# A change to a kernel

A Trainium2 kernel in Tile. Each change is traced through the code before it is run; then its result is given, and at the end why.

## The inputs

From the reference program:

~~~python
D_MODEL = 1024
BATCH = 1
SEQ = 1024
DEPTH = 1
DEC_BATCH = 1
DEC_SEQ = 32
PAST_LEN = 2048
CHUNK = 64
N_META = 16
D_CONV = 512
CONV_WIDTH = 31
N_HEADS = 8
N_KV_HEADS = 2
HEAD_DIM = 64
D_ATTN = N_HEADS * HEAD_DIM
D_KV = N_KV_HEADS * HEAD_DIM
WINDOW = 128
WIN_CHUNKS = WINDOW // CHUNK
N_BUCKETS = 32
MAX_DISTANCE = 256
D_FF = 2816
FFN_CONV_WIDTH = 3
D_IN = 2 * D_CONV + D_ATTN + 2 * D_KV
EPS = 1e-6
NEG_INF = -1e30
kernel_name = 'hymba_conformer_swa_sink_stream_step'
_drawn_inputs = setup_inputs
def setup_inputs(seed: int = 0) -> dict:
    key = jax.random.key(seed)
    ks = jax.random.split(key, 24)
    def nrm(k, shape, s):
        return jax.random.normal(k, shape, jnp.float32) * s
    win = min(WINDOW, PAST_LEN)
    return {
        'x_prompt': nrm(ks[0], (BATCH, SEQ, D_MODEL), 1.0),
        'x_sample': nrm(ks[1], (DEC_BATCH, DEC_SEQ, D_MODEL), 1.0),
        'cache_k_meta': nrm(ks[2], (DEPTH, DEC_BATCH, N_META, N_KV_HEADS, HEAD_DIM), 1.0),
        'cache_v_meta': nrm(ks[3], (DEPTH, DEC_BATCH, N_META, N_KV_HEADS, HEAD_DIM), 1.0),
        'cache_k_win': nrm(ks[4], (DEPTH, DEC_BATCH, win, N_KV_HEADS, HEAD_DIM), 1.0),
        'cache_v_win': nrm(ks[5], (DEPTH, DEC_BATCH, win, N_KV_HEADS, HEAD_DIM), 1.0),
        'state_conv_a': nrm(ks[6], (DEPTH, DEC_BATCH, CONV_WIDTH - 1, D_CONV), 0.5),
        'state_conv_ffn': nrm(ks[7], (DEPTH, DEC_BATCH, FFN_CONV_WIDTH - 1, D_FF), 0.5),
        'meta_tokens': nrm(ks[8], (N_META, D_MODEL), 1.0),
        'rel_bias_table': nrm(ks[9], (N_BUCKETS, N_HEADS), 0.5),
        'norm_mix': 1.0 + nrm(ks[10], (DEPTH, D_MODEL), 0.05),
        'w_in': nrm(ks[11], (DEPTH, D_MODEL, D_IN), D_MODEL ** -0.5),
        'conv_dw_w': nrm(ks[12], (DEPTH, CONV_WIDTH, D_CONV), CONV_WIDTH ** -0.5),
        'conv_dw_b': nrm(ks[13], (DEPTH, D_CONV), 0.01),
        'conv_ln_g': 1.0 + nrm(ks[14], (DEPTH, D_CONV), 0.05),
        'conv_ln_b': nrm(ks[15], (DEPTH, D_CONV), 0.01),
        'attn_sinks': nrm(ks[16], (DEPTH, N_HEADS), 1.0),
        'w_out': nrm(ks[17], (DEPTH, D_CONV + D_ATTN, D_MODEL), (D_CONV + D_ATTN) ** -0.5),
        'norm_ffn': 1.0 + nrm(ks[18], (DEPTH, D_MODEL), 0.05),
        'w_up': nrm(ks[19], (DEPTH, D_MODEL, 2 * D_FF), D_MODEL ** -0.5),
        'ffn_dw_w': nrm(ks[20], (DEPTH, FFN_CONV_WIDTH, D_FF), FFN_CONV_WIDTH ** -0.5),
        'ffn_dw_b': nrm(ks[21], (DEPTH, D_FF), 0.01),
        'w_down': nrm(ks[22], (DEPTH, D_FF, D_MODEL), D_FF ** -0.5),
        'norm_final': 1.0 + nrm(ks[23], (D_MODEL,), 0.05),
    }
def setup_inputs(seed=0):
    import zlib
    import numpy as np
    out = dict(_drawn_inputs(seed))
    spreads = {}
    factors = {'conv_dw_b': 6.566, 'conv_ln_b': 8.0, 'attn_sinks': 8.0, 'ffn_dw_b': 8.0}
    for name, (base, spread) in spreads.items():
        noise = np.random.default_rng([zlib.crc32(name.encode()), seed]).standard_normal(out[name].shape)
        drawn = base * np.exp(spread * noise) if base else spread * noise
        out[name] = jnp.asarray(drawn.astype(out[name].dtype))
    for name, factor in factors.items():
        out[name] = (out[name] * factor).astype(out[name].dtype)
    return out
~~~

## The kernel

This version passes the check below. Parts that the changes do not touch are left out, as marked.

~~~python
import math
import numpy as np
import concourse.bacc as bacc
import concourse.bass as bass
import concourse.tile as tile
from concourse import mybir
from concourse.bass_utils import run_bass_kernel_spmd
F32 = mybir.dt.float32
F32R = mybir.dt.float32r
AF = mybir.ActivationFunctionType
ALU = mybir.AluOpType
PSUM = bass.MemoryType.PSUM
DRAM = bass.MemoryType.DRAM
P = 128
D = 1024
KD = D // P
NMETA = 16
SEQ = 1024
NPR = NMETA + SEQ
NS = 32
T = NPR + NS
CHUNK = 64
NCH = SEQ // CHUNK
DCONV = 512
NCV = DCONV // P
CW = 31
DFF = 2816
NF = DFF // P
GF = 2
NG = NF // GF
FW = 3
NB = 32
LINE = 384
REL0 = 271
EPS = 1e-6
HD = 64
TB = ((0, 336), (336, 384), (720, 352))
H0 = NMETA - 4
OB = ((H0, 336 - H0), (336, 384), (720, 352))
YB = ((NMETA, 320), (336, 384), (720, 352))
EXTW = CW - 1 + NPR + CW - 1 + NS
ACCW = EXTW - (CW - 1)
SOFF = NPR + CW - 1
AW = (336 - H0, 384, ACCW - 720)
NPB = 8
TGS = [3.0, 3.0, 1000.0, 1000.0]
TGW = [3.0, 5.0, 6.5, 3.5, 1000.0, 1000.0, 5.0, 1000.0, 1000.0, 1000.0, 3.5, 3.5, 1000.0, 1000.0, 1000.0, 1000.0, 1000.0, 1000.0, 3.0, 3.0, 1000.0, 1000.0, 1000.0, 1000.0, 1000.0, 1000.0, 7.0, 3.5, 3.5, 3.5]
TA = [2.01, 2.74, 5.63, 6.64, 4.22, 3.28, 2.42, 2.68, 2.08, 1.57, 2.08, 2.08, 3.18, 1.41, 2.1, 0.85, 4.71, 3.21, 5.98, 2.57]
TH = 5.9
WAYS = 2
BS = ((1, 0), (1, 1), (2, 0), (2, 1))
PF = 7
START = (((0, 0), (1, 0)), ((0, 1),), ((0, 2),), ((1, 1),), ((1, 2),))
WRM = 18
FS = 1
ENDS = ((1, 0, 384), (2, 0, 352), (0, 0, 192), (0, 192, 128))
LNW = (4, 3, 9, 6, 11, 3, 11)
RS = (3, 4, 36)
WOC = (0, 2, 1, 3)
WLD = True
MANUAL = {mybir.EngineType.PE, mybir.EngineType.Activation}
MANEND = MANUAL | {mybir.EngineType.DVE}
SCA = [1, 3, 3, 3, 1, 1, 3, 2, 3, 3, 3, 1, 2, 3, 0, 1, 1, 3, 2, 2]
LN0 = 14
LNS = 21
FILL = [4, 6, 6, 2, 3, 3, 6, 1, 3, 3, 1, 4, 5, 0, 3, 6, 0, 3, 0, 3]
ORDER = [2, 3, 8, 9, 4, 5, 10, 11, 12, 13, 6, 7]
SEGS = (((0, 1, 2),), ((0, 1, 2),), ((0, 1, 2),), ((0,), (1,), (2,)))
CSD = ['12', '00']
AH = (1, 2, 1, 3, 5, 4, 5)
AG = (('00', '02'), ('h',), ('l',), ('10',), ('12',))
AT = (1, 8)
AT2 = 13
AFE = (0, 3, 18, 19)
GXW = FW - 1 + NPR + FW - 1 + NS
GOW = GXW - (FW - 1)
GS = NPR + FW - 1
MW = NMETA + 1
SEG = 3 * CHUNK
SCW = SEG + MW
KW = SEQ + MW * (-(-SEQ // SEG))
NPRE = 10
PNS = (266, 264)
PAT = (H0, H0 + 2 * 266)
TAT = (0, 266)
CHUNKS = ((0, 8), (8, 16), (16, 22))
NSUM = 1
RM = ((17, 23, 38), (33, 39, 43), (41, 46, 53))
VR = 16
BW = SEG + 2 * NMETA
SSW = 128 + NS + NMETA + 1
def _offsets(sizes):
    out, at = {}, 0
    for name, n in sizes:
        out[name] = (at, n)
        at += n
    return out, at
PRM, NPRM = _offsets([("g1", KD), ("g2", KD), ("g3", KD), ("cw", NCV * CW), ("cb", NCV), ("lg", NCV),
                      ("lb", NCV), ("fw", NF * FW), ("fb", NF), ("fst", NF * (FW - 1))])
def build():
    nc = bacc.Bacc("TRN2", target_bir_lowering=False, num_devices=1)
    def din(name, *shape):
        return nc.dram_tensor(name, shape, F32, kind="ExternalInput").ap()
    def dout(name, *shape):
        return nc.dram_tensor(name, shape, F32, kind="ExternalOutput").ap()
# ... lines 106 to 119 left out
    vmeta = din("vmeta", NMETA, P)
    yT = dout("yT", P, KD, T - NMETA)
    kmp = dout("kmp", P, NMETA)
    vmp = dout("vmp", P, NMETA)
# ... lines 124 to 130 left out
    with tile.TileContext(nc, schedule_with_timeline_sim=True) as tc:
        with tc.tile_pool(name="cons", bufs=1) as cp, tc.tile_pool(name="wp", bufs=2) as wp, \
                tc.tile_pool(name="xp", bufs=1) as xp, tc.tile_pool(name="dr", bufs=1, space=DRAM) as dp:
            body(nc, tc, cp, wp, xp, dp, locals())
    return nc
def body(nc, tc, cp, wp, xp, dp, io):
# ... lines 137 to 140 left out
    def pool(name, side):
        cm = tc.tile_pool(name=name, bufs=1, side=side, reuse_waits="tile")
        return cm, cm.__enter__()
    def close(cm):
        cm.__exit__(None, None, None)
    def new(pl, name, *shape, dt=F32):
        return pl.tile([P, *shape], dt, tag=name, name=name)
    prm = cp.tile([P, NPRM], F32, tag="prm", name="prm")
    ident = cp.tile([P, P], F32, tag="ident", name="ident")
    ones = cp.tile([P, P], F32, tag="ones", name="ones")
    stat = cp.tile([P, 48], F32, tag="stat", name="stat")
    stout = cp.tile([P, NF, 4], F32, tag="stout", name="stout")
    def pcol(name, i):
        o, _ = PRM[name]
        return prm[:, o + i:o + i + 1]
    nc.vector.memset(ones, 1.0)
    nc.vector.memset(stat, 1.0)
    mhalf = cp.tile([P, 3], F32, tag="mhalf", name="mhalf")
    nc.vector.memset(mhalf, -0.5)
    rbt = new(xp, "rb", T)
    rb = [rbt[:, t0:t0 + n] for t0, n in TB]
    cH, ph = pool("h", "right")
    HI, LO = [None] * 3, [None] * 3
    for z, name, b in ((HI, "hi", 0), (HI, "hi", 2), (LO, "lo", 2), (HI, "hi", 1), (LO, "lo", 1), (LO, "lo", 0)):
# ... lines 165 to 169 left out
    def flat(v):
        return v.rearrange("p a b -> p (a b)")
    def wload(src, dma_lo=False, dst=None):
        raw = wp.tile([P, 1024], F32, tag="raw", name="raw")
        nc.sync.dma_start(raw, src)
        hi, lo = dst or (wp.tile([P, 1024], F32R, tag="whi", name="whi"),
                         wp.tile([P, 1024], F32R, tag="wlo", name="wlo"))
        nc.scalar.copy(hi, raw)
        if dma_lo:
            nc.scalar.activation(lo, raw, AF.Copy, scale=-1.0)
            nc.gpsimd.dma_start(lo, raw, accum_op=ALU.add)
        else:
            nc.vector.tensor_tensor(out=lo, in0=raw, in1=hi.bitcast(F32), op=ALU.subtract)
        return hi, lo
    def wraw(src):
        raw = wp.tile([P, 1024], F32, tag="raw", name="raw")
        nc.sync.dma_start(raw, src)
        return raw
    def wsplit(raw, dst=None, dve=False):
        hi, lo = dst or (wp.tile([P, 1024], F32R, tag="whi", name="whi"),
                         wp.tile([P, 1024], F32R, tag="wlo", name="wlo"))
        nc.scalar.copy(hi, raw)
        if dve:
            nc.vector.tensor_tensor(out=lo, in0=raw, in1=hi.bitcast(F32), op=ALU.subtract)
        else:
            nc.scalar.activation(lo, raw, AF.Copy, scale=-1.0)
            nc.gpsimd.dma_start(lo, raw, accum_op=ALU.add)
        return hi, lo
    def split(hi, lo, src):
        nc.scalar.copy(hi, src)
        nc.vector.tensor_tensor(out=lo, in0=src, in1=hi.bitcast(F32), op=ALU.subtract)
    def mm3(ps, ks, whi, wlo, xhi, xlo, first=True, last=True):
        n = len(ks)
        for i, k in enumerate(ks):
            nc.tensor.matmul(ps, whi(k), xhi(k), start=first and i == 0, stop=False)
            nc.tensor.matmul(ps, whi(k), xlo(k), start=False, stop=False)
            nc.tensor.matmul(ps, wlo(k), xhi(k), start=False, stop=last and i == n - 1)
    def rms_steps(sums, c, div, R):
        parts = sums if isinstance(sums, list) else [sums]
        n = parts[0].shape[-1]
        subs = (0, P, n - P) if n > 2 * P else (0, n - P) if n > P else (0,)
        ss = R[:, 400:400 + len(subs)]
        v, t, r = (stat[:, c + 3 * i:c + 3 * i + len(subs)] for i in range(3))
        for i, at in enumerate(subs):
            for j, z in enumerate(parts):
                nc.tensor.matmul(ss[:, i:i + 1], z[:, at:at + P], ones[:, 0:1], start=j == 0, stop=j == len(parts) - 1)
        nc.vector.tensor_scalar(out=v, in0=ss, scalar1=1.0 / div, scalar2=EPS, op0=ALU.mult, op1=ALU.add)
        nc.gpsimd.tensor_tensor(out=r, in0=v, in1=mhalf[:, :len(subs)], op=ALU.pow)
        nc.vector.scalar_tensor_tensor(out=t, in0=r, scalar=-0.5, in1=r, op0=ALU.mult, op1=ALU.mult)
        nc.vector.tensor_tensor(out=t, in0=t, in1=v, op=ALU.mult)
        nc.vector.scalar_tensor_tensor(out=r, in0=t, scalar=1.5, in1=r, op0=ALU.add, op1=ALU.mult)
        yield
        for i in range(len(subs)):
            nc.scalar.activation(diag[i], ident, AF.Copy, scale=r[:, i:i + 1])
        yield
        for i, at in enumerate(subs):
            nc.tensor.matmul(R[:, at:at + P], ones, diag[i], start=True, stop=True)
        yield R[:, :n]
    def sq_sum(x, sums, sq, k, eng=None):
        if k == 0:
            nc.scalar.activation(sums, x, AF.Square)
            return
        nc.scalar.activation(sq, x, AF.Square)
        (eng or nc.vector).tensor_tensor(out=sums, in0=sums, in1=sq, op=ALU.add)
    def gsplit(hi, lo, x, g):
        nc.scalar.activation(hi, x, AF.Copy, scale=g)
        nc.vector.scalar_tensor_tensor(out=lo, in0=x, scalar=g, in1=hi.bitcast(F32), op0=ALU.mult, op1=ALU.subtract)
    diag = [cp.tile([P, P], F32, tag=f"diag{i}", name=f"diag{i}") for i in range(3)]
    cPS = tc.tile_pool(name="psA", bufs=1, space=PSUM, reuse_waits="tile")
    pa = cPS.__enter__()
    spots = []
    def mmt():
        if spots:
            return pa.tile([P, 512], F32, tag=spots[-1], name=spots.pop())
        return pa.tile([P, 512], F32, tag="mm", name="mm", bufs=3)
    cD, pd = pool("d1", "left")
    X = [new(pd, f"xs{b}", KD, n) for b, (t0, n) in enumerate(TB)]
    warm = pa.tile([P, 512], F32, tag="s2", name="warm", bufs=2)
# ... lines 248 to 250 left out
    for b, (t0, n) in enumerate(TB):
        if b == 0:
            pre = [[wp.tile([P, 1024], F32 if t == "raw" else F32R, tag=t, name=t) for t in ("raw", "whi", "wlo")]
# ... lines 254 to 265 left out
        for k in range(KD):
            gsplit(HI[b][:, k, :], LO[b][:, k, :], X[b][:, k, :], pcol("g1", k))
    rms1 = []
    def rms_first(b, parts):
        rms = rms_steps(parts, b * 9, D, pa.tile([P, 512], F32, tag="s2", name="R", bufs=2))
        for _ in range(2):
            next(rms)
            yield
        nc.scalar.copy(rb[b], next(rms))
        ready.append(b)
        yield
    for b, (t0, n) in enumerate(TB):
        parts = [acc[:, p, t0:t0 + n] for p in (1, 0)[:NSUM]]
        for k in range(KD):
            sq = pd.tile([P, 384], F32, tag="sqs", name="sq", bufs=6)[:, :n]
            sq_sum(X[b][:, k, :], parts[k % NSUM], sq, k // NSUM)
        rms1.append(rms_first(b, parts))
    close(cD)
    cA, pc_ = pool("ca", "left")
    CA = new(pc_, "ca", 4, T)
# ... lines 286 to 289 left out
    qm = new(pd, "qm", 4, NMETA)
    nc.gpsimd.memset(qm, 0.0)
    kT = new(pd, "kT", KW)
    vT = glu[:, 3, 0:KW]
# ... lines 294 to 307 left out
    def conv_taps(p, a0, a1, b):
        e, a = glu[:, p, :], acc[:, p, a0:a1]
        def tap(k):
            if k == 0:
                nc.vector.tensor_scalar(out=a, in0=e[:, a0:a1], scalar1=pcol("cw", p * CW), scalar2=pcol("cb", p),
                                        op0=ALU.mult, op1=ALU.add)
            else:
                nc.vector.scalar_tensor_tensor(out=a, in0=e[:, a0 + k:a1 + k], scalar=pcol("cw", p * CW + k),
                                               in1=a, op0=ALU.mult, op1=ALU.add)
        tapq.append([b, a1 - a0, tap, 0, p])
    def taps(us, behind=None):
        spare[0] += us
        with tc.high_priority(offset=-1000000):
            while tapq and spare[0] > 0:
                spare[1] = (spare[1] + 1) % min(WAYS, len(tapq))
                ch = tapq[spare[1]]
                if behind:
# ... lines 325 to 334 left out
    def bias_setup():
# ... lines 336 to 342 left out
        line = pa.tile([P, 512], F32, tag="s2", name="line", bufs=2)
        nc.tensor.matmul(line[:8, :LINE], tabt, oht, start=True, stop=True)
        nc.scalar.copy(lsb[:8], line[:8, :LINE])
        ld = dp.tile([8, LINE], F32, tag="ld", name="ld")
        yield
        nc.sync.dma_start(ld, lsb[:8])
        def hankel(off, ap):
            return bass.AP(tensor=ld.tensor, offset=ld.offset + off, ap=ap)
        t2 = acc[:, 2, 0:4 * BW]
        braw = t2.rearrange("p (a b) -> p a b", a=4)
        for a in range(2):
            rs = slice(a * 64, a * 64 + 64)
            nc.sync.dma_start(braw[rs, :, 0:208], hankel(a * LINE + 64, [[1, 64], [2 * LINE, 4], [1, 208]]))
            nc.sync.dma_start(braw[rs, :, 208:BW], hankel(a * LINE, [[1, 64], [2 * LINE, 4], [1, NMETA]]))
# ... lines 357 to 360 left out
        def sink(off, ap):
            return bass.AP(tensor=d.snk.tensor, offset=d.snk.offset + off, ap=ap)
# ... lines 363 to 371 left out
        for h in range(2):
            nb = pa.tile([P, 512], F32, tag="s2", name="nb", bufs=2)
            nbv = nb[:, :2 * BW].rearrange("p (a b) -> p a b", a=2)
            nc.tensor.matmul(nb[:, :2 * BW], anti[0], t2[:, h * 2 * BW:h * 2 * BW + 2 * BW], start=True, stop=True)
            ts = slice(2 * h, 2 * h + 2)
            for i in range(3):
                m0 = i * CHUNK
# ... lines 379 to 385 left out
        sb = pa.tile([P, 512], F32, tag="s2", name="sb", bufs=2)
        nc.tensor.matmul(sb[:, :2 * SSW], anti[1], t3[:, :2 * SSW], start=True, stop=True)
        nc.scalar.copy(flat(bsm), sb[:, :2 * SSW])
        mb = pa.tile([P, 512], F32, tag="s2", name="mb", bufs=2)
        nc.tensor.matmul(mb[:, :16], anti[2], mraw, start=True, stop=True)
        nc.scalar.copy(bme[:, 0:16], mb[:, :16])
        for i in range(3):
            at = i * CHUNK + NMETA
            nc.vector.tensor_scalar(out=bt[i][:, :, at:at + 1], in0=skr[:, 0:4].unsqueeze(2), scalar1=-1.0,
                                    scalar2=None, op0=ALU.mult)
        nc.vector.tensor_scalar(out=bme[:, 16:17], in0=skr[:, 4:5], scalar1=-1.0, scalar2=None,
                                op0=ALU.mult)
    bias_steps = bias_setup()
    def glu_edges(p):
        nc.gpsimd.memset(glu[:, p, 0:CW - 1], 0.0)
        nc.gpsimd.dma_start(glu[:, p, CW - 1 + NPR:CW - 1 + NPR + CW - 1], d.cva[p])
    for p in (0, 1, 2):
        glu_edges(p)
    def pieces(b, base, soff, blocks=TB):
        t0, n = blocks[b]
        if b < 2:
            return [(0, n, base + t0)]
        return [(0, NPR - t0, base + t0), (NPR - t0, n, base + soff)]
    def kv_pieces(b):
        t0, n = TB[b]
        out = [(0, NMETA, 0)] if b == 0 else []
        f, e = max(t0 - NMETA, 0), min(t0 + n - NMETA, SEQ)
        while f < e:
            g = min(e, (f // SEG + 1) * SEG)
            out.append((f + NMETA - t0, g + NMETA - t0, f + MW * (f // SEG + 1)))
            f = g
        return out
    slot = [0]
    def in_mm(b, w, lead=0):
        n = TB[b][1] - lead
        hv, lv = (z.rearrange("p (a b) -> p a b", a=KD) for z in w)
        ps = mmt()[:, :n]
        for k in range(KD):
            mm3(ps, [k], lambda k: hv[:, k, :], lambda k: lv[:, k, :], lambda k: HI[b][:, k, lead:],
                lambda k: LO[b][:, k, lead:], k == 0, k == KD - 1)
            for g, at in zip(rms1, RM):
                if slot[0] in at:
                    next(g)
            slot[0] += 1
            yield ps
    def lead(c, b):
        return H0 if c >= 10 and b == 0 else 0
    def in_evac(c, b, ps):
        t0, n = TB[b]
# ... lines 435 to 461 left out
            def qput(dst, a, e, shape=None):
                i0, i1 = ps[:, a - lead(c, b):e - lead(c, b)], r[:, a:e]
                if shape:
                    i0, i1 = (z.rearrange("p (c i) -> p c i", i=shape) for z in (i0, i1))
                gate.append(nc.vector.scalar_tensor_tensor(out=dst, in0=i0, scalar=-0.125, in1=i1, op0=ALU.mult,
                                                           op1=ALU.mult))
# ... lines 468 to 475 left out
    def gate_all(p):
        for a, n in ((CW - 1, NPR), (CW - 1 + SOFF, NS)):
            nc.scalar.activation(glu[:, p, a:a + n], glu[:, p, a:a + n], AF.Sigmoid)
        for b in range(3):
            for lo_, hi_, o in pieces(b, CW - 1, SOFF):
                g = glu[:, p, o:o + hi_ - lo_]
                defer.append((g, rb[b][:, lo_:hi_]))
    def taps_of(p, b):
        for seg in SEGS[p]:
            if seg[-1] == b:
                conv_taps(p, OB[seg[0]][0], OB[b][0] + AW[b], seg[0])
        if b == 2:
            nc.sync.dma_start(d.cap[p], glu[:, p, NPR:NPR + CW - 1])
            nc.sync.dma_start(d.cas[p], glu[:, p, EXTW - CW + 1:EXTW])
    pend, ready = [], []
    defer, gate = [], []
    def undefer():
        while defer:
            g, rs = defer.pop(0)
            nc.vector.tensor_tensor(out=g, in0=g, in1=rs, op=ALU.mult)
    def flush():
        undefer()
        while pend and pend[0][1] in ready:
            c, b, ps = pend.pop(0)
            if c % 2:
                undefer()
            in_evac(c, b, ps)
            if c < 8 and c % 2:
                taps_of(c // 2, b)
            if c in (4, 6) and c in ORDER[NPRE:] and b == 2:
                gate_all(c // 2)
    def in_group(c, b, w, us=0.0):
        for ps in in_mm(b, w, lead(c, b)):
            pass
        flush()
        taps(us, gate[-1].ins if gate else None)
        pend.append((c, b, ps))
    def win(c):
        return d.win[c].rearrange("p a b -> p (a b)")
    def window(c):
        n = MW + CHUNK * min(c + 1, 3)
        if c < 2:
            return 0, n
        f = CHUNK * (c - 2)
        return f + MW * (f // SEG + (c % 3 != 2)), n
    def v_rows():
        vt = pa.tile([P, 512], F32, tag="s2", name="vt", bufs=2)
# ... lines 523 to 525 left out
        for dst, off, cs in ((va, 0, [[0]] + [range(i, min(i + 4, NCH)) for i in range(1, NCH, 4)]),
                             (vb, 128, [[1]] + [range(i, min(i + 4, NCH)) for i in range(2, NCH, 4)])):
            for cc in cs:
                vt = pa.tile([P, 512], F32, tag="s2", name="vt", bufs=2)
# ... lines 530 to 541 left out
        for ps in zip(*(in_mm(b, pre[c]) for c, b in step)):
# ... lines 543 to 552 left out
    def fetch():
        if wsrc:
            raws.append(wraw(wsrc.pop(0)))
    def take(dst=None, dve=False):
        return wsplit(raws.pop(0), dst, dve)
# ... lines 558 to 584 left out
        at = f + MW * (f // SEG + 1)
# ... lines 586 to 597 left out
    def softmax_a(scores):
        u0, s0 = units
        units[0] += len(scores)
        units[1] = (s0 + 1) % 3
        m = [sm[:, s0 * 12 + 4 * i:s0 * 12 + 4 * i + 4] for i in range(3)]
        qs_ = [pb[(u0 + i) % NPB][:, :S.shape[-1]] for i, (S, bias) in enumerate(scores)]
        for i, (S, bias) in enumerate(scores):
            last = nc.vector.tensor_tensor_reduce(out=qs_[i], in0=S, in1=bias, op0=ALU.add, op1=ALU.min, scale=1.0,
                                           scalar=3e38, accum_out=m[0][:, i:i + 1])
        m.append(last.ins)
        return qs_, m
    def softmax_exp(qs_, m, half):
        for i in range(2 * half, min(2 * half + 2, len(qs_))):
            nc.scalar.activation(qs_[i], qs_[i], AF.Exp, bias=m[0][:, i:i + 1], scale=-1.0,
                                 accum_out=m[1][:, i:i + 1])
    def softmax_b(qs_, m, sca):
        nu = len(qs_)
        nc.vector.reciprocal(m[2][:, 0:nu], m[1][:, 0:nu])
        for i, q in enumerate(qs_):
            if i < nu - sca:
                nc.vector.tensor_scalar(out=q, in0=q, scalar1=m[2][:, i:i + 1], scalar2=None, op0=ALU.mult)
            else:
                nc.scalar.activation(q, q, AF.Copy, scale=m[2][:, i:i + 1])
    def score_tile():
        return pa.tile([P, 2, 256], F32, tag="s2", name="S", bufs=2)
    def o_tile():
        return pa.tile([P, 512], F32, tag="o", name="o", bufs=1)
    pts = [pa.tile([P, 2, 256], F32, tag=f"pt{i}", name=f"pt{i}") for i in range(2)]
# ... lines 626 to 628 left out
        def __init__(self, c):
            self.c, self.tok = c, NMETA + c * CHUNK
            self.at, self.n = window(c)
            self.m = min(128, self.n)
            self.bt = bt[2 - c % 3]
        def scores(self):
            n = self.n
            S2 = [score_tile() for kv in range(2)]
            for j in range(2):
                for kv in range(2):
                    ks = slice(kv * 64, kv * 64 + 64)
                    q = qp[ks, j, self.c].rearrange("p a i -> p (a i)")
                    nc.tensor.matmul(S2[kv][:, j, 0:n], q, kT[ks, self.at:self.at + n], start=True, stop=True)
            self.S = [(S2[u // 2][:, u % 2, 0:n], self.bt[:, u, SCW - n:]) for u in range(4)]
        def soft_a(self):
            if 3 <= self.c <= 5:
                m0 = CHUNK * (2 - self.c % 3)
                nc.vector.tensor_copy(self.bt[:, :, m0:m0 + NMETA], mv)
            self.q = softmax_a(self.S)
        def exps(self, half):
            softmax_exp(*self.q, half)
        def soft_b(self, sca):
            softmax_b(*self.q, sca)
        def trans(self):
            m, n = self.m, self.n
            for i, q in enumerate(self.q[0]):
                pt, j = pts[i // 2], i % 2
                nc.tensor.transpose(pt[:m, 0, j * 128:j * 128 + 128], q[:, 0:m], ident)
                if n > m:
                    nc.tensor.transpose(pt[:n - m, 1, j * 128:j * 128 + 128], q[:, m:n], ident)
        def probs(self):
            for kv in range(2):
                if self.n > 128:
                    nc.scalar.copy(ptb[kv], pts[kv])
                else:
                    nc.scalar.copy(ptb[kv][:, 0, :], pts[kv][:, 0, :])
        def outs(self):
            self.o = o_tile()
            c, m, n = self.c, self.m, self.n
            for kv in range(2):
                ks = slice(kv * 64, kv * 64 + 64)
                nc.tensor.matmul(self.o[ks, :256], va[:m, c, ks], ptb[kv][:m, 0, :], start=True, stop=n == m)
            for kv in range(2):
                ks = slice(kv * 64, kv * 64 + 64)
                if n > m:
                    nc.tensor.matmul(self.o[ks, :256], vb[:n - m, c - 1, ks], ptb[kv][:n - m, 1, :], start=False,
                                     stop=True)
        def keep(self, t=None, n=64):
            nc.scalar.copy(CA[:, :, self.tok:self.tok + n],
                           self.o[:, :4 * n].rearrange("p (a b) -> p a b", a=4))
    class Meta(Chunk):
        def __init__(self):
            self.tok = 0
        def scores(self):
            S2 = score_tile()
            for kv in range(2):
                ks = slice(kv * 64, kv * 64 + 64)
                nc.tensor.matmul(S2[ks, 0, :17], flat(qm[ks]), kT[ks, 0:MW], start=True, stop=True)
            self.S = [(S2[:, 0, :17], bme)]
        def soft_a(self):
            self.q = softmax_a(self.S)
        def trans(self):
            nc.tensor.transpose(pts[0][:16, 0, 0:128], self.q[0][0][:, 0:16], ident)
        def probs(self):
            nc.scalar.copy(ptb[0][:16, 0, 0:128], pts[0][:16, 0, 0:128])
        def outs(self):
            self.o = o_tile()
            for kv in range(2):
                ks = slice(kv * 64, kv * 64 + 64)
                nc.tensor.matmul(self.o[ks, :64], va[:16, 0, ks], ptb[0][:16, 0, kv * 64:kv * 64 + 64], start=True,
                                 stop=True)
        def keep(self):
            Chunk.keep(self, n=NMETA)
    class Sample(Meta):
        def __init__(self):
            self.tok = NPR
        def scores(self):
            self.S = []
            for kv in range(2):
                ks = slice(kv * 64, kv * 64 + 64)
                S2 = flat(score_tile())
                nc.tensor.matmul(S2[:, :SSW], flat(qs[ks]), ksx[ks, :], start=True, stop=True)
                self.S.append((S2[:, :SSW], bsm[:, kv, :]))
        def trans(self):
            for kv, q in enumerate(self.q[0]):
                nc.tensor.transpose(pts[1][:, 0, kv * 128:kv * 128 + 128], q[:, 0:128], ident)
                nc.tensor.transpose(pts[1][:48, 1, kv * 128:kv * 128 + 128], q[:, 128:176], ident)
        def probs(self):
            nc.scalar.copy(ptb[1], pts[1])
        def outs(self):
            self.o = o_tile()
            for kv in range(2):
                ks = slice(kv * 64, kv * 64 + 64)
                nc.tensor.matmul(self.o[ks, :128], vsa[:, ks], ptb[1][:, 0, kv * 128:kv * 128 + 128], start=True,
                                 stop=False)
            for kv in range(2):
                ks = slice(kv * 64, kv * 64 + 64)
                nc.tensor.matmul(self.o[ks, :128], vsb[:48, ks], ptb[1][:48, 1, kv * 128:kv * 128 + 128],
                                 start=False, stop=True)
        def keep(self):
            Chunk.keep(self, n=NS)
# ... lines 730 to 746 left out
    def ca_split(b, k0, k1, dma=False):
        t0, n = OB[b]
        for k in range(k0, k1):
            if dma:
                nc.scalar.copy(CAH[b][:, k, :], CA[:, k, t0:t0 + n])
                nc.scalar.activation(CAL[b][:, k, :], CA[:, k, t0:t0 + n], AF.Copy, scale=-1.0)
            else:
                split(CAH[b][:, k, :], CAL[b][:, k, :], CA[:, k, t0:t0 + n])
        if dma:
            nc.gpsimd.dma_start(CAL[b][:, k0:k1, :], CA[:, k0:k1, t0:t0 + n], accum_op=ALU.add)
    def after_glu():
# ... lines 758 to 760 left out
        X = [new(px, f"x{b}", KD, n) for b, (t0, n) in enumerate(OB)]
        cS, pcs = pool("cas", "right")
        for b, (t0, n) in enumerate(OB):
            CAH.append(new(pcs, f"cah{b}", 4, n, dt=F32R))
            CAL.append(new(pcs, f"cal{b}", 4, n, dt=F32R))
        for step in AG:
            for op in step:
                if op == "h":
                    raw = raws.pop(0)
                    hi, lo = (wp.tile([P, 1024], F32R, tag=t, name=t) for t in ("whi", "wlo"))
# ... lines 771 to 782 left out
    def halves(w):
        hv, lv = (z.rearrange("p (m a b) -> p m a b", m=2, a=4) for z in w)
        return [(hv[:, i], lv[:, i]) for i in range(2)]
    def ah_mm(m2, i, b):
        hi, lo = woav[m2][i]
        ps = mmt()[:, :OB[b][1]]
        for k in range(4):
            mm3(ps, [k], lambda k: hi[:, k, :], lambda k: lo[:, k, :], lambda k: CAH[b][:, k, :],
                lambda k: CAL[b][:, k, :], k == 0, k == 3)
            yield ps
    def ah_add(m2, i, b, ps):
        m, (t0, n) = 2 * m2 + i, OB[b]
        nc.scalar.copy(X[b][:, m, :], ps)
        if i == 1:
            nc.gpsimd.dma_start(X[b][:, m - 1:m + 1, :], d.xT[:, m - 1:m + 1, t0:t0 + n], accum_op=ALU.add)
    def ah_stream():
        for m2 in range(2):
            while halved[0] < 2 or not woas:
                yield
            woav[m2] = halves(woas.pop(0))
            for i in range(2):
                for k, ps in enumerate(ah_mm(m2, i, 0)):
                    if k == 3:
                        adds.append((m2, i, 0, ps))
                    yield
# ... lines 808 to 854 left out
    def ln(b):
        t0, n = OB[b]
# ... lines 857 to 873 left out
        rms = rms_steps(zs[0], 27 + (b % 2) * 9, DCONV, mu)
# ... lines 875 to 879 left out
        R = next(rms)
# ... lines 881 to 896 left out
    def tick():
        ticks[0] += 1
        for b, g in enumerate(lns):
            if len(due) == b:
                if ticks[0] < LN0 or begun and ticks[0] < begun[-1] + LNS or any(t[0] <= b for t in tapq):
                    return
                begun.append(ticks[0])
                due.append(ticks[0])
            if ticks[0] >= due[b]:
                due[b] = ticks[0] + next(g, 1000)
    whl, wres, squared, CVH, CVL = {}, [], [], [], []
    def open_cv():
        nonlocal cG
        close(cG)
        cG, pd = pool("d3", "left")
        for b, (t0, n) in enumerate(OB):
            CVH.append(new(pd, f"cvh{b}", 4, n, dt=F32R))
            CVL.append(new(pd, f"cvl{b}", 4, n, dt=F32R))
        for m in range(2):
            wres.append((new(pd, f"wrh{m}", 1024, dt=F32R), new(pd, f"wrl{m}", 1024, dt=F32R)))
# ... lines 917 to 921 left out
        for k, ps in enumerate(ah_mm(m2, i, b)):
# ... lines 923 to 944 left out
    BH = new(ph, "bh", KD, T - H0, dt=F32R)
    BL = new(ph, "bl", KD, T - H0, dt=F32R)
    rbg = new(ph, "rbg", GXW)
    nc.gpsimd.memset(rbg[:, GS:GS + 2], 1.0)
    xd = dp.tile([P, KD, T - H0], F32, tag="xd", name="xd")
    yd = dp.tile([NF, P, T], F32, tag="yd", name="yd")
    def conv_half(b, rms):
        t0, n = OB[b]
        at = t0 - H0
# ... lines 954 to 969 left out
    def rms2(b, pl, tag):
        R = pl.tile([P, 512], F32, tag=tag, name="R", bufs=2)
        rms = rms_steps(rb[b][:, :OB[b][1]], (b % 2) * 9, D, R)
        for _ in range(2):
            next(rms)
            yield
        z = next(rms)
        for lo_, hi_, o in pieces(b, FW - 1, GS, OB):
            nc.scalar.copy(rbg[:, o:o + hi_ - lo_], z[:, lo_:hi_])
        yield
# ... lines 980 to 987 left out
    THI = [new(pt_, f"th{p}", 3, 4, n, dt=F32R) for p, n in enumerate(PNS)]
    TLO = [new(pt_, f"tl{p}", 3, 4, n, dt=F32R) for p, n in enumerate(PNS)]
    gx0 = new(pt_, "gx0", GXW)
# ... lines 991 to 995 left out
    with tc.tile_pool(name="psB", bufs=1, space=PSUM, reuse_waits="tile") as pf:
        def mmt():
            return pf.tile([P, 512], F32, tag="mm", name="mm", bufs=6)
# ... lines 999 to 1002 left out
        def rows_of(f):
            return rows1 if f > 1 and f % 2 == 0 else rows0
        free = []
        def hilo(hi, lo, raw):
            nc.scalar.copy(hi, raw)
            nc.vector.tensor_tensor(out=lo, in0=raw, in1=hi.bitcast(F32), op=ALU.subtract)
        def kv(z):
            return z.rearrange("p (a b) -> p a b", b=P)
        def up_src(f, u):
            return d.wup[f, u].rearrange("p a b -> p (a b)")
# ... lines 1013 to 1015 left out
        def w_plain(f, u, hi, lo):
            raw = wraw(up_src(f, u))
            hilo(hi, lo, raw)
            ups[f, u] = kv(hi), kv(lo)
        def w_forms(f):
# ... lines 1021 to 1027 left out
            A, B = slice(0, 512), slice(512, 1024)
# ... lines 1029 to 1062 left out
        def product(ps, q, p, f, first):
            hi, lo = ups[f].prod[q]
            for j in range(4):
                xh, xl = moving(q, p, j)
                for w, x, i in ((hi, xh, 0), (hi, xl, 1), (lo, xh, 2)):
                    nc.tensor.matmul(ps, w[:, j, :], x, start=first and j + i == 0, stop=j == 3 and i == 2,
                                     skip_group_check=True)
        def x_cols(k, a, n):
            out = []
            for b, (t0, w) in enumerate(OB):
                lo_, hi_ = max(a, t0), min(a + n, t0 + w)
                if lo_ < hi_:
                    out.append((lo_ - a, hi_ - a, X[b][:, k, lo_ - t0:hi_ - t0]))
            return out
        def t_stage(p):
# ... lines 1078 to 1081 left out
            for j in range(4):
                h = hraw[j % 2]
                for i, k in enumerate((j, 4 + j)):
                    for lo_, hi_, src in x_cols(k, PAT[p], 2 * n):
                        nc.scalar.activation(h[:, 2 * i * n + lo_:2 * i * n + hi_], src, AF.Copy, scale=pcol("g2", k))
                b11, b12, b21, b22 = (h[:, i * n:i * n + n] for i in range(4))
                tt_(out=tr[:, 0], in0=b12, in1=b11, op=ALU.subtract)
# ... lines 1089 to 1093 left out
        def t4_stage(p):
            n = PNS[p]
            b = PAT[p] - H0 + n
            hilo(BH[:, 0:4, b:b + n], BL[:, 0:4, b:b + n], t4s[p][:, 0:4 * n].rearrange("p (a b) -> p a b", a=4))
        def g_at(tok):
            return tok + FW - 1
        def g_pieces(a, n):
            if a + n <= NPR:
                return [(0, n, a + FW - 1)]
            return [(0, NPR - a, a + FW - 1), (NPR - a, n, GS + FW - 1)]
        def gate_start(f):
            nc.gpsimd.tensor_copy(rows_of(f)[0][:, GS:GS + 2], fst[:, f, :])
        def gate_done(f):
            G, Tm, _ = rows_of(f)
            nc.vector.tensor_tensor(out=G[:, NMETA:], in0=G[:, NMETA:], in1=rbg[:, NMETA:], op=ALU.mult)
            nc.gpsimd.tensor_copy(stout[:, f, 0:2], G[:, NPR:NPR + 2])
            nc.gpsimd.tensor_copy(stout[:, f, 2:4], G[:, GXW - 2:GXW])
            nc.vector.tensor_scalar(out=Tm[:, NMETA:], in0=G[:, NMETA:GOW], scalar1=pcol("fw", f * FW),
                                    scalar2=pcol("fb", f), op0=ALU.mult, op1=ALU.add)
            for k in range(1, FW):
                nc.vector.scalar_tensor_tensor(out=Tm[:, NMETA:], in0=G[:, NMETA + k:k + GOW],
                                               scalar=pcol("fw", f * FW + k), in1=Tm[:, NMETA:],
                                               op0=ALU.mult, op1=ALU.add)
            nc.scalar.activation(Tm[:, NMETA:], Tm[:, NMETA:], AF.Silu)
            nc.vector.tensor_tensor(out=Tm[:, NMETA:], in0=Tm[:, NMETA:], in1=rbg[:, NMETA + FW - 1:], op=ALU.mult)
        def y_done(f):
            _, Tm, Y = rows_of(f)
            nc.vector.tensor_tensor(out=Y[:, NMETA:NPR], in0=Y[:, NMETA:NPR], in1=Tm[:, NMETA:NPR], op=ALU.mult)
            nc.vector.tensor_tensor(out=Y[:, NPR:T], in0=Y[:, NPR:T], in1=Tm[:, GS:GOW], op=ALU.mult)
            nc.sync.dma_start(yd[f][:, NMETA:T], Y[:, NMETA:T])
        def evac(f, p, what, ps):
            G, _, Y = rows_of(f)
# ... lines 1126 to 1128 left out
            ga = G[:, g_at(a0):g_at(a0) + n]
            gb = [(lo_, hi_, G[:, o:o + hi_ - lo_]) for lo_, hi_, o in g_pieces(b0, n)]
            add = nc.vector.tensor_tensor
            if what == 1:
                nc.scalar.copy(ga, ps)
            elif what == 2:
                add(out=ga, in0=ga, in1=ps, op=ALU.add)
            elif what == 5:
                nc.scalar.copy(yb, ps)
            elif what == 6:
                for lo_, hi_, z in gb:
                    nc.scalar.copy(z, ps[:, lo_:hi_])
            elif what == 7:
                add(out=yb, in0=yb, in1=ps, op=ALU.add)
            elif what == 3:
                for lo_, hi_, z in gb:
                    add(out=z, in0=z, in1=ps[:, lo_:hi_], op=ALU.add)
            else:
                nc.scalar.copy(ya, ps)
        BANK = {1: 0, 6: 0, 7: 0, 4: 0, 5: 1, 3: 1, 2: 2}
        SEQ_ = (1, 5, 6, 2, 7, 3, 4)
        FIRST = (1, 5, 2)
# ... lines 1151 to 1166 left out
        region.__enter__()
        last_rms = rms2(2, pf, "nm")
        def group(f, u, p, c):
            n = PNS[p]
# ... lines 1171 to 1175 left out
            G, _, Y = rows_of(f)
            if u:
                nc.scalar.copy(Y[:, a:a + n], ps)
            else:
                for lo_, hi_, o in g_pieces(a, n):
                    nc.scalar.copy(G[:, o:o + hi_ - lo_], ps[:, lo_:hi_])
        plain = [wp.tile([P, 1024], F32R, tag=t, name=t) for t in ("whi", "wlo", "whi", "wlo")]
        w_plain(0, 0, *plain[:2])
# ... lines 1184 to 1201 left out
        for i, (u, p, c) in enumerate(((0, 1, 0), (0, 1, 1), (1, 1, 0), (1, 1, 1), (0, 0, 0), (0, 0, 1), (1, 0, 0), (1, 0, 1))):
            group(1, u, p, c)
            if i == 3:
# ... lines 1205 to 1209 left out
                free += [wp.tile([P, 1024], F32R, tag="raw", name="rawr") for _ in range(2)]
# ... lines 1211 to 1222 left out
        def rows(z, n):
            z = z.rearrange("p a b c -> p (a b c)") if len(z.shape) == 4 else flat(z) if len(z.shape) == 3 else z
            w = T - H0 if n == KD else ny
            return [z[:, i * w:i * w + ny] for i in range(n)]
        trow = [(h, l) for p in range(2) for h, l in zip(rows(THI[p], 3), rows(TLO[p], 3))]
        trow = [trow[i] for i in (0, 3, 1, 4, 2, 5)]
        sr = rows(sl, 4)
        yrow = trow + [(sr[0], sr[1]), (sr[2], sr[3])] + list(zip(rows(BH, KD), rows(BL, KD))) + trow
        first = [xf[1][:, 0:ny], xf[1][:, ny:2 * ny], xf[2][:, 0:ny], xf[2][:, ny:2 * ny], rbt[:, 0:ny]]
        first += first[:3]
        later = [gx0[:, 0:ny], rbt[:, 0:ny]]
        def y_load(f):
            raw = first[f] if f < CHUNKS[0][1] else later[f % 2]
            nc.sync.dma_start(raw, yd[f][:, NMETA:T])
            hilo(*yrow[f], raw)
# ... lines 1238 to 1242 left out
        nscr = [0]
        def scr(n):
            nscr[0] += 1
            return scrs[nscr[0] % len(scrs)][:, :n]
        dn = [0]
        def d_load(ci, m):
            f0, f1 = CHUNKS[ci]
            w = (f1 - f0) * P
            if ci == 2 and m:
                hi, lo = last_w[m]
            else:
                hi, lo = dring[dn[0] % 2]
                dn[0] += 1
            raw = wp.tile([P, 1024], F32, tag="raw", name="raw")
            nc.sync.dma_start(raw[:, :w], d.wdn[m, :, f0:f1, :].rearrange("p a b -> p (a b)"))
            hilo(hi[:, :w], lo[:, :w], raw[:, :w])
            return kv(hi[:, :w]), kv(lo[:, :w])
        def d_mm(ps, ci, w, b, o, n):
            f0, f1 = CHUNKS[ci]
            at = YB[b][0] - NMETA + o
            mm3(ps, range(f1 - f0), lambda k: w[0][:, k, :], lambda k: w[1][:, k, :],
                lambda k: yrow[f0 + k][0][:, at:at + n], lambda k: yrow[f0 + k][1][:, at:at + n])
        def XY(b, m):
            return X[b][:, m, YB[b][0] - OB[b][0]:]
        AFTER = {(5, 1): (0, 1), (6, 1): (2, 3), (7, 1): (4, 5), (3, 1): (6, 7)}
        wn = []
        for f in range(2, NF):
# ... lines 1270 to 1279 left out
            for _ in forms or ():
                pass
        ends = {}
        order = [(ci, m) for ci in range(3) for m in range(KD)]
        for i, (ci, m) in enumerate(order[:2 * KD]):
            w = wn.pop(0)
            wn.append(d_load(*order[i + 1]))
            if ci and m > 4 and m < 7:
                ends[m - 4] = d_load(2, m - 4)
            for b in (1, 2, 0):
                ps = mmt()[:, :YB[b][1]]
                d_mm(ps, ci, w, b, 0, YB[b][1])
                if ci == 0:
                    nc.scalar.copy(XY(b, m), ps)
                    if m % 2:
                        t0, n = YB[b]
                        nc.gpsimd.dma_start(X[b][:, m - 1:m + 1, t0 - OB[b][0]:], xd[:, m - 1:m + 1, t0 - H0:t0 - H0 + n],
                                            accum_op=ALU.add)
                else:
                    nc.vector.tensor_tensor(out=XY(b, m), in0=XY(b, m), in1=ps, op=ALU.add)
            if ci == 0:
                y_load(CHUNKS[1][0] + m)
            elif m < 6:
                y_load(CHUNKS[2][0] + m)
        region.__exit__(None, None, None)
        def EX(pos, k):
            b, o, n = ENDS[pos]
            return X[b][:, k, YB[b][0] - OB[b][0] + o:][:, :, :n] if isinstance(k, slice) else XY(b, k)[:, o:o + n]
        def final(pos, parts):
            b, o, n = ENDS[pos]
            t0 = YB[b][0] + o
            rms = rms_steps(parts, 27 + (pos % 2) * 9, D, pf.tile([P, 512], F32, tag="nm", name="R", bufs=2))
            for _ in range(2):
                next(rms)
                yield
            R = next(rms)
            yield
            w = 2 if pos + 1 < len(ENDS) else 4
            for k in range(KD):
                nc.vector.scalar_tensor_tensor(out=EX(pos, k), in0=EX(pos, k), scalar=pcol("g3", k), in1=R,
                                               op0=ALU.mult, op1=ALU.mult)
                if (k + 1) % w == 0:
                    nc.sync.dma_start(d.yT[:, k + 1 - w:k + 1, t0 - NMETA:t0 - NMETA + n],
                                      EX(pos, slice(k + 1 - w, k + 1)))
                if k % 2:
                    yield
        scrs = [z[:, i:i + 384] for z in (rbg, gx0) for i in (0, 384)]
        fin = None
        region = tc.manual_schedule(engines=MANEND)
        region.__enter__()
        ends[0] = wn[0]
        ends[3] = d_load(2, 3)
        for pos, (b, o, n) in enumerate(ENDS):
            last = pos + 1 == len(ENDS)
            for m in range(KD):
                if not pos and m + 4 < KD:
                    ends[m + 4] = d_load(2, m + 4)
                ps = mmt()[:, :n]
                d_mm(ps, 2, ends[m], b, o, n)
                nc.vector.tensor_tensor(out=EX(pos, m), in0=EX(pos, m), in1=ps, op=ALU.add)
                if m == 0:
                    parts = [rb[b][:, o:o + n]]
                if m + last < KD:
                    sq_sum(EX(pos, m), parts[0], scr(n), m, nc.gpsimd)
                else:
                    parts.append(scr(n))
                    nc.scalar.activation(parts[-1], EX(pos, m), AF.Square)
                if pos and m >= FS:
                    next(fin, None)
            for _ in fin or ():
                pass
            fin = final(pos, parts)
        for _ in fin:
            pass
        region.__exit__(None, None, None)
        nc.gpsimd.dma_start(d.cfo, stout)
        close(cR)
        close(cT)
        close(cH)
        close(cX)
def _buckets():
    rel = np.arange(LINE, dtype=np.int32) - REL0
    nb = NB // 2
    me = nb // 2
    n = np.abs(rel)
    nf = np.maximum(n, 1).astype(np.float32)
    big = me + (np.log(nf / np.float32(me)) / np.float32(math.log(256 / me)) * np.float32(nb - me)).astype(np.int32)
    big = np.minimum(big, nb - 1)
    return np.where(rel > 0, nb, 0) + np.where(n < me, n, big)
def _constants():
    ident = np.eye(P, dtype=np.float32)
    cst = [ident]
    for w in (64, 32, 16):
        a = np.zeros((P, P), np.float32)
        i = np.arange(P)
        a[i, (i // w) * w + (w - 1 - i % w)] = -1.0
        cst.append(a)
    oh = np.zeros((NB, LINE), np.float32)
    oh[_buckets(), np.arange(LINE)] = 1.0
    return np.ascontiguousarray(np.stack(cst, 1)), oh
def kernel(x_prompt, x_sample, cache_k_meta, cache_v_meta, cache_k_win, cache_v_win, state_conv_a, state_conv_ffn,
           meta_tokens, rel_bias_table, norm_mix, w_in, conv_dw_w, conv_dw_b, conv_ln_g, conv_ln_b, attn_sinks, w_out,
           norm_ffn, w_up, ffn_dw_w, ffn_dw_b, w_down, norm_final):
    def f(a):
        return np.asarray(a, dtype=np.float32)
# ... lines 1385 to 1404 left out
    def fm(a, n):
        return f(a).reshape(n, P).T
# ... lines 1407 to 1421 left out
    r = run_bass_kernel_spmd(build(), [ins], core_ids=[0]).results[0]
    y = r["yT"].transpose(2, 1, 0).reshape(T - NMETA, D)
    def kvs(a):
        return c(a).reshape(1, 1, a.shape[0], 2, HD)
    def cv(a):
        return c(a.transpose(2, 0, 1).reshape(1, 1, CW - 1, DCONV))
    def cf(a):
        return c(a.transpose(2, 1, 0).reshape(1, 1, FW - 1, DFF))
# ... lines 1430 to 1433 left out
~~~

## The check

Each version is built for the chip and then run in the instruction-level simulator with its race detector on. The run must end, and the outputs must be finite and agree with the reference within bounds. A version can fail by a data race, a semaphore race, a deadlock, NaN or inf, wrong values, a read of memory that it has not written, or a refusal by the build. The simulator fills memory that was never written with NaN and refuses most reads of bytes that still belong to an earlier tile. Tile gives a tile its slot at its first write; tiles of one tag take their slots in the order in which the code first writes them, while other ready work may be reordered; a deadlock over slots is found when the kernel is built. The race detector takes semaphore waits and drains, with what follows from them, as order. Queue order serves between TensorE's matmuls and transposes, except in the row-tile case below; on another engine it does not order a compute instruction's write after an earlier compute instruction's read, whatever the distance. It also counts as data races, when nothing orders them, two engines on one PSUM bank and 32-partition quadrant, reads included; two matmuls from different row tiles of one tiling mode into one bank and quadrant; and two Pool instructions in which different Q7 cores both read or both write the same 16 partitions, the cores being counted from each operand's start partition. A wait on an engine's compute instruction covers its earlier compute instructions. Most reads of SBUF or PSUM bytes last written under another tensor's name are refused, padding included.

## Change 1, to the kernel above

~~~diff
--- before.py
+++ after.py
@@ -53,7 +53,8 @@
 START = (((0, 0), (1, 0)), ((0, 1),), ((0, 2),), ((1, 1),), ((1, 2),))
 WRM = 18
 FS = 1
-ENDS = ((1, 0, 384), (2, 0, 352), (0, 0, 192), (0, 192, 128))
+ENDN = 400
+ENDS = ((NMETA + 256, ENDN), (NMETA + 656, ENDN), (NMETA, 256))
 LNW = (4, 3, 9, 6, 11, 3, 11)
 RS = (3, 4, 36)
 WOC = (0, 2, 1, 3)
@@ -1257,9 +1258,9 @@
             nc.sync.dma_start(raw[:, :w], d.wdn[m, :, f0:f1, :].rearrange("p a b -> p (a b)"))
             hilo(hi[:, :w], lo[:, :w], raw[:, :w])
             return kv(hi[:, :w]), kv(lo[:, :w])
-        def d_mm(ps, ci, w, b, o, n):
+        def d_mm(ps, ci, w, t0, n):
             f0, f1 = CHUNKS[ci]
-            at = YB[b][0] - NMETA + o
+            at = t0 - NMETA
             mm3(ps, range(f1 - f0), lambda k: w[0][:, k, :], lambda k: w[1][:, k, :],
                 lambda k: yrow[f0 + k][0][:, at:at + n], lambda k: yrow[f0 + k][1][:, at:at + n])
         def XY(b, m):
@@ -1288,7 +1289,7 @@
                 ends[m - 4] = d_load(2, m - 4)
             for b in (1, 2, 0):
                 ps = mmt()[:, :YB[b][1]]
-                d_mm(ps, ci, w, b, 0, YB[b][1])
+                d_mm(ps, ci, w, *YB[b])
                 if ci == 0:
                     nc.scalar.copy(XY(b, m), ps)
                     if m % 2:
@@ -1302,48 +1303,47 @@
             elif m < 6:
                 y_load(CHUNKS[2][0] + m)
         region.__exit__(None, None, None)
-        def EX(pos, k):
-            b, o, n = ENDS[pos]
-            return X[b][:, k, YB[b][0] - OB[b][0] + o:][:, :, :n] if isinstance(k, slice) else XY(b, k)[:, o:o + n]
         def final(pos, parts):
-            b, o, n = ENDS[pos]
-            t0 = YB[b][0] + o
+            t0, n = ENDS[pos]
             rms = rms_steps(parts, 27 + (pos % 2) * 9, D, pf.tile([P, 512], F32, tag="nm", name="R", bufs=2))
             for _ in range(2):
                 next(rms)
                 yield
             R = next(rms)
             yield
-            w = 2 if pos + 1 < len(ENDS) else 4
+            w = 2 if pos + 1 < len(ENDS) else 1
             for k in range(KD):
-                nc.vector.scalar_tensor_tensor(out=EX(pos, k), in0=EX(pos, k), scalar=pcol("g3", k), in1=R,
-                                               op0=ALU.mult, op1=ALU.mult)
+                for lo_, hi_, x in x_cols(k, t0, n):
+                    nc.vector.scalar_tensor_tensor(out=x, in0=x, scalar=pcol("g3", k), in1=R[:, lo_:hi_],
+                                                   op0=ALU.mult, op1=ALU.mult)
                 if (k + 1) % w == 0:
-                    nc.sync.dma_start(d.yT[:, k + 1 - w:k + 1, t0 - NMETA:t0 - NMETA + n],
-                                      EX(pos, slice(k + 1 - w, k + 1)))
+                    for lo_, hi_, x in x_cols(slice(k + 1 - w, k + 1), t0, n):
+                        nc.sync.dma_start(d.yT[:, k + 1 - w:k + 1, t0 - NMETA + lo_:t0 - NMETA + hi_], x)
                 if k % 2:
                     yield
-        scrs = [z[:, i:i + 384] for z in (rbg, gx0) for i in (0, 384)]
+        scrs = [z[:, i:i + ENDN] for z in (rbg, gx0) for i in (0, ENDN)]
         fin = None
         region = tc.manual_schedule(engines=MANEND)
         region.__enter__()
         ends[0] = wn[0]
         ends[3] = d_load(2, 3)
-        for pos, (b, o, n) in enumerate(ENDS):
+        for pos, (t0, n) in enumerate(ENDS):
             last = pos + 1 == len(ENDS)
             for m in range(KD):
                 if not pos and m + 4 < KD:
                     ends[m + 4] = d_load(2, m + 4)
                 ps = mmt()[:, :n]
-                d_mm(ps, 2, ends[m], b, o, n)
-                nc.vector.tensor_tensor(out=EX(pos, m), in0=EX(pos, m), in1=ps, op=ALU.add)
+                d_mm(ps, 2, ends[m], t0, n)
                 if m == 0:
-                    parts = [rb[b][:, o:o + n]]
-                if m + last < KD:
-                    sq_sum(EX(pos, m), parts[0], scr(n), m, nc.gpsimd)
-                else:
-                    parts.append(scr(n))
-                    nc.scalar.activation(parts[-1], EX(pos, m), AF.Square)
+                    parts = [rbt[:, t0:t0 + n]]
+                to = parts[0] if m == 0 else scr(n)
+                for lo_, hi_, x in x_cols(m, t0, n):
+                    nc.vector.tensor_tensor(out=x, in0=x, in1=ps[:, lo_:hi_], op=ALU.add)
+                    nc.scalar.activation(to[:, lo_:hi_], x, AF.Square)
+                if 0 < m < KD - last:
+                    nc.gpsimd.tensor_tensor(out=parts[0], in0=parts[0], in1=to, op=ALU.add)
+                elif m:
+                    parts.append(to)
                 if pos and m >= FS:
                     next(fin, None)
             for _ in fin or ():
~~~

### Trace

1. Hunks in the diff's order.
 - Constants: `ENDS` becomes three (token, width) pairs, (272, 400), (672, 400), (16, 256), with `ENDN = 400`.
 - `d_mm`: takes a token `t0`; the column in `yrow` becomes `t0 - NMETA`.
 - The `ci` 0 and 1 loop: passes `*YB[b]`.
 - `EX` is removed. `final` walks `x_cols` pieces of `X[b]`, reads `R[:, lo_:hi_]` from the PSUM tag "nm", and stores to `yT` per piece; the last position's group width goes from 4 to 1.
 - `scrs`: four 400-column slices of `rbg` and `gx0`.
 - End loop: `ps` of tag "mm" is up to 400 wide, `parts[0]` is a slice of `rbt`, and the squares are written piecewise on ScalarE, then added on GpSimd.

2. `ENDS` and token coverage. Do the three ranges cover the output once? `yT` has `T - NMETA` = 1088 - 16... The constants settle it: NPR = 1040, NS = 32, so T = 1072 and the output has 1056 columns. The ranges land at 256..656, 656..1056 and 0..256. That is 1056 columns with no overlap.

3. `d_mm`. Does the old call give the same column? For `YB[1]` = (336, 384) the old value was 336 - 16 + 0 = 320, and the new one is 320. For the end positions, `at` is 256, 656 and 0, and `at + n` is 656, 1056 and 256. Each `yrow` slice is `ny` wide; `y_load` fills it from `yd[f][:, NMETA:T]`, which is 1056 columns. The last slice ends exactly there. The matmul output is 400 fp32 = 1600 bytes, inside one 2 KiB bank.

4. `x_cols` with the new ranges. `OB` is (12, 324), (336, 384), (720, 352).
 - Position 0, tokens 272..672: b=0 gives (0, 64, `X[0][:, k, 260:324]`); b=1 gives (64, 400, `X[1][:, k, 0:336]`).
 - Position 1, tokens 672..1072: b=1 gives (0, 48, columns 336..384); b=2 gives (48, 400, columns 0..352).
 - Position 2, tokens 16..272: b=0 gives (0, 256, columns 4..260).
 All lie inside their tiles. With a slice for `k` the same index yields a three-dimensional view, and `d.yT[:, k + 1 - w:k + 1, ...]` has matching width `hi_ - lo_`. For `w = 1` the slice still keeps the middle dimension. The stores close without fault.

5. Squares and sums. Is `parts[0]` written whole before GpSimd reads it? At m=0, `to = parts[0]`, and both pieces together write all `n` columns by ScalarE. `rbt[:, t0:t0 + n]` ends at 1072 = T, the width of `rbt`. For m = 1..7 at positions 0 and 1, `0 < m < KD - last` with `last` False holds, so GpSimd adds `to`; at position 2 m=7 goes to `parts.append(to)`. All operands of the GpSimd add are SBUF, which the Trainium skill's PSUM page requires of that engine. `rbt` also served as `later[1]` for `y_load`; `hilo` read it from there, and these are tracked accesses on the same tile name, so the new write waits for those reads. Closed by the tile's access history.

6. `scrs`. `GXW` = 2 + 1040 + 2 + 32 = 1076; slices 0..400 and 400..800 fit in both `rbg` and `gx0`. Four slots rotate, and `scr(n)[:, :n]` is filled piecewise over all `n` before the add. The reuse four squares later overwrites what GpSimd read, ordered through the tile. No shortfall here.

7. `stat` columns: 27 + 9 = 36, plus at most 9, ends at 45, under 48. The three `subs` give three columns each for `v`, `t`, `r`. Fine.

8. `rms_steps` with the new width. The helper is unchanged, but its argument is not: `n = parts[0].shape[-1]` is now 400. Does `subs` still cover the row?
 `subs = (0, P, n - P) if n > 2 * P else ...`
 - Old widths: 384 gives (0, 128, 256), covering 0..384 exactly; 352 gives (0, 128, 224), overlapping but whole; 192 gives (0, 64).
 - Position 0, n = 400: (0, 128, 272). The blocks are 0..128, 128..256 and 272..400. Columns 256..271 belong to none.
 - Position 1, n = 400: the same.
 - Position 2, n = 256: 256 > 256 is false, 256 > 128 gives (0, 128), covering 0..256.
 So three blocks of 128 reach at most 384 columns, and 400 leaves 16 uncovered.

9. Does any other line write those columns of `R`? The writers of `R` are
 `nc.tensor.matmul(ss[:, i:i + 1], ...)`, into columns 400..402, and
 `nc.tensor.matmul(R[:, at:at + P], ones, diag[i], start=True, stop=True)`, into 0..127, 128..255 and 272..399. The first set does not collide with the third block, which ends at 399. Nothing writes 256..271 of this tile: `start=True` clears bits over the bank but, by the Trainium skill's PSUM page, leaves the data of bytes that the matmul does not write.

10. Is the gap read? `yield R[:, :n]` returns columns 0..399. In `final(0, ...)`, k = 0, piece 0 reads `R[:, 0:64]`, which is written. Piece 1 reads `in1=R[:, 64:400]` on VectorE, which includes 256..271. These correspond to tokens 528..543, real output tokens. The read is unavoidable: `final` for position 0 is advanced by `next(fin, None)` from position 1, m = 1 on, and drained after that position's m loop.

11. What do those bytes hold? The tile is a fresh `pf.tile([P, 512], F32, tag="nm", name="R", bufs=2)`. The slot's bank was used earlier, by the `rms2` tiles of this tag or by a psA tile (psA fills eight banks: mm 3, s2 2, o, pt0, pt1). `last_rms` for b=2 wrote 0..352 of its own tile, so in its slot 256..271 hold the earlier `R`'s values. In the other slot they hold whatever an earlier tile left, or were never written. Either way the new tile has not written them, and the check refuses most reads of bytes still belonging to an earlier tile. If nothing had ever been written there, it is a read of unwritten memory with NaN in it.

12. Could something fail earlier? The matmul widths, engines and shapes in steps 3 to 6 are legal for the build, and the read at step 10 stays inside the 512-column tile, so no bound is crossed. PSUM sharing: the ScalarE square reads `X` in SBUF, not `ps`; only VectorE reads `ps`, after TensorE, with the tile's dependency. For slots, "mm" still has six buffers and "nm" two, with one `R` per `final`, and `fin` is drained before the next is created. No cycle arises from the printed lines.

13. Weighing. The gap in step 8 is certain on every schedule and is met at the first k of position 0's `final`; position 1 would repeat it. Values and races elsewhere closed. The forecast is a refused read of stale or unwritten PSUM columns 256..271 of `R`; NaN or wrong scale for tokens 528..543 would only be its consequence.

Verdict before the run: it reads memory that it has not written, or goes out of bounds (chance of passing: 3 in 100).

### Result

The version read memory that it had not written, or went out of bounds.

~~~text
RuntimeError: Attempt to read data for psum tensor R_10226 (id: 366) accessed memory that's potentially conflicting with
  - pt1_1667 (line 626, 
~~~

## Trying a fix

Step 8 already found it: three blocks of 128 leave columns 256..271 of a 400-wide R unwritten. The message's R_10226 is that read, and pt1_1667, line 626, is the earlier PSUM tile that step 11 allowed for. The rest of the message is cut.

~~~diff
--- before.py
+++ after.py
@@ -157,5 +157,5 @@
     nc.vector.memset(ones, 1.0)
     nc.vector.memset(stat, 1.0)
-    mhalf = cp.tile([P, 3], F32, tag="mhalf", name="mhalf")
+    mhalf = cp.tile([P, 4], F32, tag="mhalf", name="mhalf")
     nc.vector.memset(mhalf, -0.5)
     rbt = new(xp, "rb", T)
@@ -209,7 +209,8 @@
         parts = sums if isinstance(sums, list) else [sums]
         n = parts[0].shape[-1]
-        subs = (0, P, n - P) if n > 2 * P else (0, n - P) if n > P else (0,)
+        subs = (0, P, 2 * P, n - P) if n > 3 * P else (0, P, n - P) if n > 2 * P else (0, n - P) if n > P else (0,)
+        sw = max(3, len(subs))
         ss = R[:, 400:400 + len(subs)]
-        v, t, r = (stat[:, c + 3 * i:c + 3 * i + len(subs)] for i in range(3))
+        v, t, r = (stat[:, c + sw * i:c + sw * i + len(subs)] for i in range(3))
         for i, at in enumerate(subs):
             for j, z in enumerate(parts):
@@ -221,9 +222,11 @@
         nc.vector.scalar_tensor_tensor(out=r, in0=t, scalar=1.5, in1=r, op0=ALU.add, op1=ALU.mult)
         yield
-        for i in range(len(subs)):
+        for i in range(min(3, len(subs))):
             nc.scalar.activation(diag[i], ident, AF.Copy, scale=r[:, i:i + 1])
         yield
         for i, at in enumerate(subs):
-            nc.tensor.matmul(R[:, at:at + P], ones, diag[i], start=True, stop=True)
+            if i > 2:
+                nc.scalar.activation(diag[i % 3], ident, AF.Copy, scale=r[:, i:i + 1])
+            nc.tensor.matmul(R[:, at:at + P], ones, diag[i % 3], start=True, stop=True)
         yield R[:, :n]
     def sq_sum(x, sums, sq, k, eng=None):
~~~

At n = 400 the blocks start at 0, 128, 256 and 272, so R is whole; the four sums take columns 400..403. stat ends exactly at 48, and its shared columns 36..38 are tracked. The fourth block reuses diag[0] after the first matmul has read it, so no further diag tile is needed. The main risks are a refusal over mhalf's extra column or a second fault that the refused read had hidden. Chance of passing: 86 in 100.

The patched version passed the check.

The run confirms that the patched lines close the gap and that no second fault followed, in the simulator and not on a chip. It cures the fault and keeps the 400-wide positions. It adds some order: the fourth `diag` write waits for the first matmul, and positions 0 and 1 share `stat` columns 36..38. No run tested a hunk alone. The printed lines show no other call of `rms_steps` wider than 384.

## Why change 1 failed

The rule is the check's: most reads of bytes still belonging to an earlier tile are refused, VectorE's read of `R` here among them. A fresh `R` tile owns only the columns that its own matmuls write. Before the change these lines were protected by their widths alone: at 384 or less, three blocks of 128 leave no gap.

A chip would be harmed: by the Trainium skill's PSUM page a matmul leaves unwritten bytes as they were, so tokens 528..543, and at position 1 tokens 928..943, are scaled by stale bytes. That is not run.

The trace in hindsight. Step 8 decided it, by working `subs` out at 400; steps 9 and 10 correctly followed this to the read.

One figure is false: step 2 has "`T - NMETA` = 1088 - 16"; T is 1072, so it is 1072 - 16 = 1056, as the same step then says. The `x_cols` pieces and the `scrs` slices inside 1076 hold. Step 7's end at 45 holds for three blocks; with the four blocks of the patched version it becomes 48, the full width of `stat`.

Step 11 left open which earlier owner the bytes had; the message settles it as a psA tile, one of the possibilities listed there.

To carry over. When a change widens a row that a helper covers with a fixed number of blocks, work out the block starts at the new width and check that every column read afterwards is written. Here three blocks of 128 stop at 384.
